# A change to a kernel

A Trainium2 kernel in raw Bass. Each change is traced through the code before it is run; then its result is given, and at the end why.

## The inputs

From the reference program:

~~~python
D_MODEL = 1024
BATCH = 1
SEQ = 1024
DEPTH = 2
GRID_W = 64
CTX_LEN = 256
D_MIX = 1024
HEAD_DIM = 64
EPS = 1e-6
A_GROUPS = 4
A_WIDTH = A_GROUPS * HEAD_DIM
CHUNK = 128
B_HEADS = 8
B_KV_HEADS = 2
B_GROUP = B_HEADS // B_KV_HEADS
B_WIDTH = B_HEADS * HEAD_DIM
B_KV_WIDTH = B_KV_HEADS * HEAD_DIM
Q_BLOCK = 128
ATTN_SCALE = HEAD_DIM ** -0.5
ROPE_THETA = 10000.0
HALF_ROT = HEAD_DIM // 2
ROPE_FREQS = HALF_ROT // 2
C_HEADS = 4
C_WIDTH = C_HEADS * HEAD_DIM
M_CHUNK = 128
F_BIAS_LO = 3.0
F_BIAS_HI = 6.0
SPLIT_SIZES = (A_WIDTH, A_WIDTH, A_WIDTH,
               B_WIDTH, B_KV_WIDTH, B_KV_WIDTH, B_WIDTH,
               C_WIDTH, C_WIDTH, C_WIDTH, C_WIDTH, C_WIDTH, 4 * C_HEADS)
D_IN = 3 * A_WIDTH + 2 * B_WIDTH + 2 * B_KV_WIDTH + 5 * C_WIDTH + 4 * C_HEADS
DEPTH_2 = 1
GLA_HEADS = 4
GLA_DK = 128
GLA_DV = 256
GLA_RANK = 16
GLA_TAU = 16.0
GLA_CHUNK = 64
GLA_QK = GLA_HEADS * GLA_DK
GLA_V = GLA_HEADS * GLA_DV
RET_HEADS = 4
RET_DK = 128
RET_DV = 256
def setup_inputs(seed=0):
    out = dict(first_inputs(seed))
    for name, value in second_inputs(seed + 1).items():
        if name != "x":
            out[name + "_2"] = value
    return out
def setup_inputs(seed=0):
    import zlib
    import numpy as np
    out = dict(_drawn_inputs(seed))
    spreads = {}
    factors = {'b_s': 8.0,
     'g_q': 8.0,
     'g_k': 8.0,
     'g_head': 5.52,
     'b_router_group_2': 3.547,
     'b_router_expert_2': 3.763}
    for name, (base, spread) in spreads.items():
        noise = np.random.default_rng([zlib.crc32(name.encode()), seed]).standard_normal(out[name].shape)
        drawn = base * np.exp(spread * noise) if base else spread * noise
        out[name] = __import__('jax').numpy.asarray(drawn.astype(out[name].dtype))
    for name, factor in factors.items():
        out[name] = (out[name] * factor).astype(out[name].dtype)
    return out
~~~

## The kernel

This version passes the check below. Parts that the changes do not touch are left out, as marked.

~~~python
from contextlib import ExitStack
import numpy as np
import concourse.bass as bass
from concourse import mybir
F32 = mybir.dt.float32
I32 = mybir.dt.int32
U32 = mybir.dt.uint32
ALU = mybir.AluOpType
ACT = mybir.ActivationFunctionType
AX = mybir.AxisListType.X
NC_T = 2
NL_T = 8
NT = NC_T + NL_T
T = NT * 128
ARENA = 53200
# ... lines 16 to 24 left out
        self.sem, self.step, self.n, self.at, self.counted = sem, step, 0, {}, False
    def by(self, *key):
        self.n += self.step
        assert self.at.setdefault(key, self.n) == self.n, key
        return self.sem, self.step
    def of(self, *key):
        return self.sem, (self.at[key] if self.counted else self.at.get(key, 1))
# ... lines 32 to 38 left out
    def seq(self, e, ins):
        self.n += 1
        ins.then_inc(self.sem, 1)
        e.wait_ge(self.sem, self.n)
# ... lines 43 to 51 left out
def bc(ap, n):
    return ap.unsqueeze(len(ap.shape)).broadcast_to(list(ap.shape) + [n])
def mid(ap, n):
    p, m = ap.shape
    return ap.unsqueeze(1).broadcast_to([p, n, m])
# ... lines 57 to 59 left out
        ins = e.matmul(out, l, r, start=(i == 0), stop=(i == n - 1))
# ... lines 61 to 63 left out
        ins = e.transpose(o, i, idn)
# ... lines 65 to 71 left out
        self.arena, self.at = arena, 0
# ... lines 73 to 87 left out
    before = None
# ... lines 89 to 92 left out
        before = u
    next(before, None)
    next(before, None)
def program(nc, I, out):
    with ExitStack() as ctx:
        arena = ctx.enter_context(nc.sbuf_tensor("arena", [128, ARENA], F32))
# ... lines 99 to 106 left out
        def signal(name, step=1):
# ... lines 108 to 116 left out
        P = [psum[:, i, :] for i in range(8)]
# ... lines 118 to 123 left out
        vo, ao, go = own("vector_step"), own("scalar_step"), own("gpsimd_step")
# ... lines 125 to 133 left out
        al = Arena(arena)
# ... lines 135 to 168 left out
        acop, aexp, arst = signal("a_copied"), signal("a_exponentials"), signal("a_rstd")
        vsta, vcop, vmul = signal("v_statistics"), signal("v_copied"), signal("v_products")
        gmul = signal("g_products")
# ... lines 172 to 212 left out
        def a_setup(e):
            e.wait_ge(*const_ready())
            e.wait_ge(*vmul.of("eps"))
            for i in range(2):
                if i:
                    e.wait_ge(*vmul.of("silu", 0))
                e.activation(ctmp, cvec[:, i], ACT.Exp, scale=-1.0).then_inc(*aexp.by("silu", i))
# ... lines 220 to 257 left out
        def v_ada_mod(e, n, g, bank):
            dst = (MODs[0], MODs[1], MOD2)[n]
            e.wait_ge(*turned.of("ada", n, g))
            d_ = dst[:, 4 * g:4 * g + 4, :]
            vo.seq(e, e.tensor_reduce(d_, bank.rearrange("p (a j x) -> p a x j", a=4, j=4)[:, :, 0:2, :], AX, ALU.add))
            e.tensor_tensor(d_, d_, bc(badd[n][:, 4 * g:4 * g + 4], 2), ALU.add).then_inc(*vmul.by("ada", n, g))
        al.at = top
# ... lines 265 to 298 left out
        def v_am(e, l):
# ... lines 300 to 302 left out
            e.tensor_tensor(AM, AM, bc(gns[:, l, :], 2), ALU.mult).then_inc(*vmul.by("am", l))
        def mod_of(l):
            return (MODs[0], MODs[1], MOD2)[l]
        def a_norm_out(e, l, t, b):
# ... lines 307 to 309 left out
            for j in range(4):
                ins = e.activation(xT[:, j, tile(t)], b[:, tile(j)], ACT.Identity,
                                   bias=mod_of(l)[:, j, v:v + 1], scale=AM[:, j, v:v + 1])
# ... lines 313 to 346 left out
        al.at = keep
# ... lines 348 to 387 left out
        def pe_gm(e, l):
            if l == 0:
                pe_gm_tile(e, l, 0)
            for p in range(NT // 2 + 1):
# ... lines 392 to 400 left out
                if p:
                    if p == 1:
                        e.wait_ge(*stage_in.of("gm", l))
                    for t in gm_pair(l, p - 1):
                        x_ = vu[:, t % 4, :]
# ... lines 406 to 459 left out
        def v_gm_tile(e, l, t):
            x_ = vu[:, t % 4, :]
            v4 = x_[:, 0:256].rearrange("p (g d) -> p g d", g=4)
# ... lines 463 to 465 left out
            m = vo.did(e.tensor_tensor(t1, x_, x_, ALU.mult))
# ... lines 467 to 471 left out
            e.tensor_tensor(t1, t1, x_, ALU.mult).then_inc(*vmul.by("gmarg", l, t))
# ... lines 473 to 478 left out
            m = vo.did(e.tensor_tensor(x_, t2, x_, ALU.mult))
            yield
            e.wait_ge(*m)
            m = vo.did(e.tensor_reduce(st[:, 0:4], v4, AX, ALU.add))
# ... lines 483 to 487 left out
            m = vo.did(e.tensor_tensor(v4, v4, bc(st[:, 0:4], 64), ALU.subtract))
# ... lines 489 to 493 left out
            e.tensor_reduce(st[:, 4:8], q4, AX, ALU.add).then_inc(*vsta.by("gm", l, t))
            yield
            e.wait_ge(*arst.of("gm", l, t))
            e.tensor_tensor(v4, v4, bc(st[:, 4:8], 64), ALU.mult).then_inc(*vmul.by("gmn", l, t))
# ... lines 498 to 508 left out
            m = vo.did(e.tensor_tensor(t4, t4, x_[:, 256:512], ALU.mult))
# ... lines 510 to 515 left out
            e.tensor_tensor(q4, P[4 + t % 2][:, 0:256].rearrange("p (g d) -> p g d", g=4), bc(bsT, 64), ALU.add
# ... lines 517 to 529 left out
        al.at = keep
# ... lines 531 to 538 left out
        def qk_parts(t, kind):
            n = 2 if kind == "k" else 8
            x_ = KV[:, t, 0:128] if kind == "k" else qs[:, t % 4, :]
            y_, z_, st = t1b[:, t % 2, 0:64 * n], t2b[:, t % 2, 0:64 * n], stb[:, t % 2, 0:n]
            return n, x_, y_, z_, st
# ... lines 544 to 576 left out
        def a_qk(e, l):
            def norm(t, kind):
                n, x_, y_, z_, st = qk_parts(t, kind)
# ... lines 580 to 612 left out
        def g_qk(e, l):
            def part(t, kind):
                n, x_, y_, z_, st = qk_parts(t, kind)
# ... lines 616 to 619 left out
                e.tensor_tensor(y_, x_, x_, ALU.mult).then_inc(*gmul.by("sq", l, t, kind))
                yield
                if t >= NC_T:
                    x5 = x_.rearrange("p (h r s f) -> p h r s f", h=n, r=2, s=2)
                    z5 = z_.rearrange("p (h r s f) -> p h r s f", h=n, r=2, s=2)
# ... lines 625 to 627 left out
                    for r in range(2):
                        for s in range(2):
                            ins = e.tensor_tensor(z5[:, :, r, s, :], x5[:, :, r, 1 - s, :], mid(s5[:, r, s, :], n), ALU.mult)
# ... lines 631 to 637 left out
        def v_qk(e, l):
            e.wait_ge(*qk_in.of("qk", l))
            def part(t, kind):
                n, x_, y_, z_, st = qk_parts(t, kind)
                x3 = x_.rearrange("p (h d) -> p h d", h=n)
                y3 = y_.rearrange("p (h d) -> p h d", h=n)
                e.wait_ge(*gmul.of("sq", l, t, kind))
                e.tensor_reduce(st, y3, AX, ALU.add).then_inc(*vsta.by("qk", l, t, kind))
                yield
                e.wait_ge(*arst.of("qk", l, t, kind))
                m = vo.did(e.tensor_tensor(x3, x3, bc(st, 64), ALU.mult))
                yield
                e.wait_ge(*m)
                ins = e.tensor_tensor(x3, x3, mid(gqk[:, 0 if kind == "q" else 1, :], n), ALU.mult)
                if t >= NC_T:
# ... lines 653 to 655 left out
                    m = vo.did(e.tensor_tensor(y3, x3, mid(rope[:, t - NC_T, 0:64], n), ALU.mult))
# ... lines 657 to 659 left out
                    ins = e.tensor_tensor(x_, y_, z_, ALU.add)
# ... lines 661 to 714 left out
        al.at = mark
# ... lines 716 to 748 left out
        def pe_att(e, l):
# ... lines 750 to 783 left out
            for u in range(len(units) + 3):
                if u < len(units):
# ... lines 786 to 789 left out
                    for r, a_, b_ in score_parts(l, u):
                        if (r, a_, n) == (1, 0, T):
                            e.wait_ge(*prod.of("scores", l, u, 0, T))
                        ins = e.matmul(att_scores(l, u, r)[:, a_:b_], qT[64 * r:64 * r + 64, h // 2, tile(t)],
                                       kT[64 * r:64 * r + 64, h // 4, a_:b_], start=True, stop=True)
                        if (r, b_) in ((0, T), (0, n - 256), (1, 256), (1, T)) or n < T:
                            ins.then_inc(*prod.by("scores", l, u, r, b_))
# ... lines 797 to 819 left out
        def v_att(e, l):
            units, last = att_units(l), None
            for u in range(len(units) + 3):
                if u < len(units):
                    st = sts[:, u % 6, :]
                    if att_tiles(l, u) == NT:
                        e.wait_ge(*prod.of("scores", l, u, 1, T))
                        vo.seq(e, e.tensor_reduce(st[:, 3:4], S5[:, 1536:2560], AX, ALU.max))
                        e.wait_ge(*prod.of("scores", l, u, 0, 1024))
                        e.wait_ge(*prod.of("scores", l, u, 1, 256))
                        vo.seq(e, e.tensor_reduce(st[:, 0:2], P[2].rearrange("p (r n) -> p r n", r=2), AX, ALU.max))
                        for r in (1, 0):
                            if r == 0:
                                vo.seq(e, e.tensor_reduce(st[:, 2:3], S5[:, 0:1024], AX, ALU.max))
                            e.tensor_scalar(st[:, 2 + r:3 + r], st[:, 2 + r:3 + r], st[:, r:r + 1], -0.125, ALU.max, ALU.mult
                                            ).then_inc(*vsta.by("att", l, u, r))
                    else:
                        e.wait_ge(*prod.of("scores", l, u, 0, 256))
                        e.wait_ge(*prod.of("scores", l, u, 1, 256))
                        for r in (1, 0):
                            vo.seq(e, e.tensor_reduce(st[:, 2 + r:3 + r], att_scores(l, u, r), AX, ALU.max))
# ... lines 841 to 848 left out
                if x >= 0:
# ... lines 850 to 857 left out
                    e.tensor_reduce(att2, y4.rearrange("p r k d -> p r d k"), AX, ALU.add).then_inc(*vmul.by("att", l, x))
# ... lines 859 to 866 left out
        def a_att(e, l):
            units = att_units(l)
            for u in range(len(units) + 2):
# ... lines 870 to 874 left out
                if u < len(units):
                    n, st = att_tiles(l, u) * 128, sts[:, u % 6, :]
                    if u > 1:
                        e.wait_ge(*turned.of("P", l, u - 2, att_tiles(l, u - 2) // 2 - 1))
                    for r in (1, 0):
                        e.wait_ge(*vsta.of("att", l, u, r))
                        e.activation(Pm[:, u % 2, r * n:(r + 1) * n], att_scores(l, u, r), ACT.Exp, bias=st[:, 2 + r:3 + r],
                                     scale=0.125, accum_out=st[:, 4 + r:5 + r]).then_inc(*aexp.by("att", l, u, r))
# ... lines 883 to 894 left out
        al.at = keep
# ... lines 896 to 906 left out
        al.at = chunk_end
# ... lines 908 to 913 left out
        al.at = top
# ... lines 915 to 929 left out
        def rows4(d):
            return slice(32 * d, 32 * d + 4)
# ... lines 932 to 1019 left out
        def a_ml(e, l):
# ... lines 1021 to 1036 left out
            for p, t in enumerate(ML4):
                e.wait_ge(*proj.of("ml4", l, t))
                e.activation(kc(t), P[p % 2][:, 0:256].rearrange("p (a b) -> p a b", a=2), ACT.Copy, scale=0.125
# ... lines 1040 to 1042 left out
                if p == 0:
                    e.wait_ge(*vsta.of("lf", l))
                    ao.seq(e, e.activation(B, LF, ACT.Abs))
                    ao.seq(e, e.activation(B, B, ACT.Exp, scale=-1.0))
                    e.activation(B, B, ACT.Ln, bias=1.0).then_inc(*aexp.by("soft", l))
# ... lines 1048 to 1074 left out
        def v_gate_rows(e, l):
# ... lines 1076 to 1080 left out
            vo.seq(e, e.scalar_tensor_tensor(LF, LF, 0.0, B, ALU.min, ALU.subtract))
            for d in range(2):
                r = rows4(d)
                def view(ap, a_, b_):
                    return ap[r, b_ - 1:a_ - 1 if a_ else None:-1] if d else ap[r, a_:b_]
# ... lines 1086 to 1090 left out
                for a_, b_ in ((0, NC_T * 128), (NC_T * 128, T)):
                    vo.seq(e, e.tensor_tensor_scan(view(M_, a_, b_), view(LILF[:, 1, :], a_, b_), view(LILF[:, 0, :], a_, b_),
                                                   init, ALU.add, ALU.max))
                    init = M_[r, a_:a_ + 1] if d else M_[r, b_ - 1:b_]
            vo.seq(e, e.tensor_tensor(Wd, LI, B, ALU.subtract))
            e.tensor_tensor(NM, B, M, ALU.subtract).then_inc(*vsta.by("nm", l))
            e.wait_ge(*vsta.of("nm", l))
        def v_gate_ends(e, l):
            e.wait_ge(*gmul.of("stack", l))
            for d in range(2):
                r = rows4(d)
                to, frm, m3 = by_chunk(stack[r, :]), by_chunk(NM[r, :]), by_chunk(M[r, :])
                if d == 0:
                    e.tensor_copy(to[:, 0, :], frm[:, 0, :])
                    e.tensor_tensor(to[:, 1:NT, :], frm[:, 1:NT, :], bc(m3[:, 0:NT - 1, 127], 128), ALU.add)
                else:
# ... lines 1107 to 1109 left out
                    e.tensor_tensor(to[:, NC_T:NT - 1, :], frm[:, NC_T:NT - 1, :], bc(m3[:, NC_T + 1:NT, 0], 128), ALU.add)
                ins = e.tensor_tensor(by_chunk(stack[64 + 32 * d:68 + 32 * d, :]), by_chunk(Wd[r, :]),
                                      bc(frm[:, :, 0 if d else 127], 128), ALU.add)
            ins.then_inc(*vsta.by("stack", l))
            e.wait_ge(*vsta.of("stack", l))
            for d in range(2):
                r = rows4(d)
                ends = by_chunk(stack[r, :])[:, :, 0 if d else 127]
                ins = e.tensor_tensor(dx[r], bc(ends, 4), mid(ident[r, 32 * d:32 * d + 4], NT), ALU.mult)
# ... lines 1119 to 1138 left out
        def a_gate_cols(e, l):
# ... lines 1140 to 1147 left out
            for d in range(2):
                e.activation(colM[:, :, d, :], m3[:, :, 32 * d:32 * d + 4], ACT.Exp, scale=-1.0)
# ... lines 1150 to 1155 left out
        def g_kw(e, l, q):
# ... lines 1157 to 1162 left out
            e.tensor_tensor(kw[:, q % 4, :].rearrange("p (a h n) -> p a h n", a=2, h=2),
                            kc(c).rearrange("p a (h n) -> p a h n", h=2),
                            bc(colA[:, c, 2 + d, :].rearrange("p (a h) -> p a h", a=2), 64), ALU.mult
# ... lines 1166 to 1183 left out
        def v_inc(e, l, q):
# ... lines 1185 to 1189 left out
            for j in range(2):
                js = slice(65 * j, 65 * j + 65)
# ... lines 1192 to 1201 left out
        def g_arg(e, l, n):
            for d in range(2):
# ... lines 1204 to 1206 left out
                e.tensor_tensor(a3, a3, mid(mneg[:, d, :], 4), ALU.add).then_inc(*gmul.by("arg", l, d, n))
        def a_arg(e, l, n):
            c = tiles_of(l)[n]
            for d in range(2):
# ... lines 1211 to 1213 left out
                for h in range(4):
                    ins = e.activation(Dm[:, d, tile(h)], NMb[:, d, tile(h)], ACT.Exp, bias=colW[:, c, d, h:h + 1])
# ... lines 1216 to 1249 left out
        def v_scores(e, l, n):
# ... lines 1251 to 1254 left out
            for d in range(2):
                s = psum[:, 6:8, 260:390] if d else psum[:, 2:4, 256:386]
                ins = e.tensor_tensor(nd[:, d, :].rearrange("p (j r n) -> p r j n", j=2, r=2),
                                      s.rearrange("p r (j n) -> p r j n", j=2),
                                      bc(colA[:, c, d, :].rearrange("p (j r) -> p r j", r=2), 65), ALU.mult)
# ... lines 1260 to 1265 left out
        def v_heads(e, l, n):
            c, s_ = tiles_of(l)[n], scst[:, n % 2, 0:8]
# ... lines 1268 to 1273 left out
            vo.seq(e, e.scalar_tensor_tensor(s_, n8[:, :, 64], -1.0, n8[:, :, 64], ALU.mult, ALU.max))
            vo.seq(e, e.tensor_tensor(s_, s_, colM[:, c].rearrange("p d h -> p (d h)"), ALU.max))
            vo.seq(e, e.reciprocal(s_, s_))
            vo.seq(e, e.tensor_tensor(n8[:, :, 0:64], n8[:, :, 0:64], bc(s_, 64), ALU.mult))
# ... lines 1278 to 1281 left out
        def v_head_norm(e, l, n):
            e.wait_ge(*gmul.of("sq", l, n))
            e.tensor_reduce(scst[:, n % 2, 8:12], sqb.rearrange("p (h n) -> p h n", h=4), AX, ALU.add
# ... lines 1285 to 1288 left out
        def g_heads(e, l, n):
# ... lines 1290 to 1296 left out
            go.seq(e, e.tensor_tensor(H3, H3, bc(scst[:, n % 2, 8:12], 64), ALU.mult))
# ... lines 1298 to 1338 left out
        def v_gate_diag(e, l, n):
# ... lines 1340 to 1343 left out
            for q in range(2):
# ... lines 1345 to 1347 left out
                e.tensor_tensor(dg[:, q], mid(ident, 4), bc(cols, 128), ALU.mult).then_inc(*vsta.by("gate_row", l, n, q))
# ... lines 1349 to 1478 left out
        def a_out(e, l):
# ... lines 1480 to 1486 left out
            def stats(key, t, src, s_):
# ... lines 1488 to 1490 left out
                e.activation(sqo, src, ACT.Square, accum_out=s_).then_inc(*arst.by(key + "s", l, t))
            def root(key, t, s_):
                e.wait_ge(*arst.of(key + "s", l, t))
                a_inv_root(e, s_, 1024).then_inc(*arst.by(key, l, t))
# ... lines 1495 to 1607 left out
        al.at = top
        xnT_2 = al(8, T)
        mask_at = al.at - 1024
        lmask, AF = al(8, 128), al(8)
        work = al.at
        OT, Yc = al(8, 1024), al(8, 1024)
        ret_work = al.at
# ... lines 1615 to 1617 left out
        al.at = work
        BF, BB, VT, KT, QT = [0, 0], [0, 0], [0, 0], [0, 0], [0, 0]
# ... lines 1620 to 1623 left out
        E, KF, KDF, KDB = al(T), al(2, 128), al(2, 128), al(2, 128)
# ... lines 1625 to 1650 left out
        def due(g, slots, after=0):
            return [(h, i) for h in range(4) for i, s in enumerate(slots) if SLOTS * h + s + after == g]
        def due_next(g, slots, after=0):
            first, later = slots
# ... lines 1655 to 1670 left out
        def sp_gla_const(e):
            sp_gg_weights(e, 0)
            e.wait_ge(*turned.of("norm", 2, 0, 1))
            e.dma_start(lmask, I["k_lmask"]).then_inc(*stage_in.by("lmask"))
# ... lines 1675 to 1697 left out
        LR_COLS = [slice(128 * NC_T, 128 * NC_T + 512), slice(0, 128 * NC_T), slice(128 * NC_T + 512, T)]
# ... lines 1699 to 1718 left out
        def pe_gla_z(e, h, i):
            d, n = divmod(i, 3)
            a_, b_ = COLS3[n]
# ... lines 1722 to 1729 left out
            e.matmul(z_bank(h, i)[:, 0:b_ - a_], WLR[:, d, :], LRT[:, a_:b_], start=True, stop=True).then_inc(*proj.by("z", h, i))
        def a_gla_z(e, h, i):
# ... lines 1732 to 1734 left out
            e.activation((BF, BB)[d][h % 2][:, a0:a1], z_bank(h, i)[:, 0:a1 - a0], ACT.Identity, bias=bz[:, 4 * d + h:4 * d + h + 1]
                         ).then_inc(*acop.by("z", h, i))
        def a_gla_soft(e, h, i):
            d, n = divmod(i, 3)
            if n == 0:
# ... lines 1740 to 1744 left out
                ao.seq(e, e.activation(E, (BF, BB)[d][h % 2], ACT.Abs))
            elif n == 1:
                ao.seq(e, e.activation(E, E, ACT.Exp, scale=-1.0))
            else:
                e.activation(E, E, ACT.Ln, bias=1.0).then_inc(*aexp.by("soft", h, d))
        def v_gla_decay(e, h, i):
            d, n = divmod(i, 3)
            b_ = (BF, BB)[d][h % 2]
            if n == 0:
                e.wait_ge(*aexp.of("soft", h, d))
                vo.seq(e, e.tensor_scalar(b_, b_, 0.0, 0.0625, ALU.min, ALU.mult))
                vo.seq(e, e.scalar_tensor_tensor(E, E, -0.0625, b_, ALU.mult, ALU.add))
                return
            for c in range(5 * n - 5, 5 * n):
                v_, e_ = b_[:, tile(c)], E[:, tile(c)]
                if d:
                    v_, e_ = v_[:, ::-1], e_[:, ::-1]
                ins = e.tensor_tensor_scan(v_, ones, e_, 0.0, ALU.mult, ALU.add)
# ... lines 1763 to 1768 left out
        def a_gla_end(e, h, i):
            b_, order = BB[h % 2], back_order()
            if i == 0:
                a_gla_dec(e, h, 1)
            for n in range(5 * i, min(5 * i + 5, NT - 1)):
                c = order[n]
                ins = e.activation(E[:, tile(c)], b_[:, tile(c)], ACT.Exp, scale=-1.0, bias=b_[:, 128 * c:128 * c + 1])
# ... lines 1776 to 1812 left out
        def a_gla_tile(e, h, f):
# ... lines 1814 to 1821 left out
            if t >= NC_T:
                ins = e.activation(tmb[:, f % 2, 0:128], b[:, 0:128], ACT.Copy, scale=float(128 ** -0.5))
# ... lines 1824 to 1866 left out
        def a_gla_forth_end(e, h, c):
            b_ = BF[h % 2]
# ... lines 1869 to 1874 left out
            e.activation(KF[:, c % 2, :], b_[:, tile(c)], ACT.Exp, scale=-1.0, bias=b_[:, 128 * c + 127:128 * c + 128]
# ... lines 1876 to 1923 left out
        def v_gla_differences(e, h, hf, n):
            f4, b4, q4, k4, rf, rb_ = gla_level(h, hf, n)
            qk_free(e, h, hf, n)
            e.tensor_tensor(q4[:, :, 1, :], f4[:, :, 1, :], rf, ALU.subtract)
            e.tensor_tensor(k4[:, :, 0, :], rf, f4[:, :, 0, :], ALU.subtract).then_inc(*vsta.by("level", h, hf, n))
        def g_gla_differences(e, h, hf, n):
# ... lines 1930 to 1932 left out
            e.tensor_tensor(q4[:, :, 0, :], b4[:, :, 0, :], rb_, ALU.subtract)
            e.tensor_tensor(k4[:, :, 1, :], rb_, b4[:, :, 1, :], ALU.subtract).then_inc(*gmul.by("level_arg", h, hf, n))
# ... lines 1935 to 1968 left out
        def v_gla_scores(e, h, s):
            hf, n = s // 8, s % 8 - 1
            ac3 = gla_half(h, hf)[4]
            if n < 0:
                e.wait_ge(*prod.of("diagonal", h, hf))
                if not (h or hf):
                    e.wait_ge(*stage_in.of("lmask"))
                e.tensor_tensor(ac3, P[0].rearrange("p (c t) -> p c t", c=4),
                                lmask[:, 7, :].unsqueeze(1).broadcast_to([128, 4, 128]), ALU.mult
# ... lines 1978 to 1981 left out
            e.copy_predicated(ac3, lmask[:, n, :].bitcast(I32).unsqueeze(1).broadcast_to([128, 4, 128]),
# ... lines 1983 to 2192 left out
        al.at = ret_work
# ... lines 2194 to 2260 left out
        al.at = ret_work
# ... lines 2262 to 2265 left out
        lm = lmask.rearrange("p a b -> p (a b)")
# ... lines 2267 to 2318 left out
        def a_ret_in(e, h):
            order = back_order()
            for p in range(NT + 1):
                if p < NT:
# ... lines 2323 to 2329 left out
                    ins = e.activation(tmr[:, i, 128:256], P[i][:, 128:256], ACT.Copy, scale=float(128 ** -0.5))
# ... lines 2331 to 2343 left out
        def v_ret_in(e, h):
            order = back_order()
            vo.seq(e, e.memset(Sfr[:, 0, :], 0.0))
            for p in range(NT + 1):
# ... lines 2348 to 2351 left out
                if NC_T <= p < NT:
# ... lines 2353 to 2355 left out
                    e.tensor_tensor(ty.rearrange("p (a d) -> p a d", a=2), tmr[:, i, :].rearrange("p (a d) -> p a d", a=2),
                                    mid(rope2[:, i, 0:128], 2), ALU.mult).then_inc(*vsta.by("ret_rope", h, p))
# ... lines 2358 to 2469 left out
        def v_ret_out(e, h):
            e.wait_ge(*stage_in.of("ret", h))
            v_ret_scores(e, h, NC_T)
            for c in range(NC_T, NT):
                i = c % 2
                g_, o_, s1, s2 = ggr[:, i, :], tmr[:, i, :], rst2[:, 4 * i:4 * i + 1], rst2[:, 4 * i + 1:4 * i + 2]
# ... lines 2476 to 2478 left out
                v_logsig(e, g_, gzr[:, i, :], g_).then_inc(*vsta.by("ret_gate", h, c))
                e.wait_ge(*aexp.of("ret_gates", h, c))
                e.tensor_tensor(g_, gzr[:, i, :], g_, ALU.mult).then_inc(*vmul.by("ret_gate", h, c))
# ... lines 2482 to 2489 left out
                e.scalar_tensor_tensor(o_, o_, s2, g_, ALU.mult, ALU.mult).then_inc(*vmul.by("ret_o", h, c))
# ... lines 2491 to 2519 left out
        def g_ret_out(e, h):
# ... lines 2521 to 2523 left out
            for c in range(NC_T, NT):
# ... lines 2525 to 2527 left out
                e.tensor_tensor(QFr[:, i, :].rearrange("p (d t) -> p d t", d=2), mid(qTr[:, ts], 2), rqd, ALU.mult
# ... lines 2529 to 2551 left out
        al.at = ret_work
# ... lines 2553 to 2625 left out
        def a_out2(e):
# ... lines 2627 to 2632 left out
            for t in range(NL_T + 1):
                if t >= 2:
                    a_logits(e, t - 2)
                if t:
                    u = t - 1
                    e.wait_ge(*turned.of("hn", u, 0))
                    for j in range(4):
                        ins = e.activation(OT[:, j, tile(u)], P[4][:, tile(j)], ACT.Identity,
                                           bias=MOD2[:, 24 + j, 0:1], scale=AF[:, j:j + 1])
                    ins.then_inc(*acop.by("hn", u))
                if t < NL_T:
                    s_ = ss2[:, t:t + 1]
# ... lines 2645 to 2647 left out
                    e.activation(sq2, XO[:, t, :], ACT.Square, accum_out=s_).then_inc(*arst.by("out2s", t))
                    e.wait_ge(*arst.of("out2s", t))
                    a_inv_root(e, s_, 1024).then_inc(*arst.by("out2", t))
# ... lines 2651 to 2660 left out
        def v_out2(e):
# ... lines 2662 to 2669 left out
            for t in range(NL_T + 1):
# ... lines 2671 to 2688 left out
                if t < NL_T:
                    s_ = ss2[:, t:t + 1]
                    e.wait_ge(*arst.of("out2", t))
                    e.tensor_scalar(Yc[:, t, :], XO[:, t, :], s_, None, ALU.mult).then_inc(*vmul.by("hn", t))
# ... lines 2693 to 2700 left out
        def v_choose(e, a, b):
            n = b - a
            def step(ins):
                vo.seq(e, ins)
            def pick_first(oh, val, vmax, m, r_, t_):
                step(e.tensor_tensor(oh, val, bc(vmax, m), ALU.is_equal))
                step(e.tensor_tensor(oh, oh, mid(r_, n), ALU.mult))
                step(e.tensor_reduce(t_, oh, AX, ALU.max))
                step(e.tensor_tensor(oh, oh, bc(t_, m), ALU.is_equal))
            ts = slice(a, b)
            gl, el, g_, x_ = LG[:, ts, 0:4], LG[:, ts, 4:36], go_[:, ts], gx[:, ts]
            m1, m2, oh1, oh2, s_ = em[:, ts], em2[:, ts], OH[:, 0, ts], OH[:, 1, ts], s8[:, :, ts]
            e.wait_ge(*vmul.of("logits", b - 1))
            step(e.tensor_reduce(s_[:, 0], gl, AX, ALU.max))
            pick_first(g_, gl, s_[:, 0], 4, rev[:, 0:4], s_[:, 1])
            e.tensor_tensor(x_, gl, bc(s_[:, 0], 4), ALU.subtract).then_inc(*vsta.by("gx", a))
            step(e.tensor_scalar(g_, g_, -1.0, 1e30, ALU.add, ALU.mult))
            step(e.tensor_copy(m2, el))
            step(e.tensor_tensor(m1.rearrange("p t (g x) -> p (t g) x", g=4), m2.rearrange("p t (g x) -> p (t g) x", g=4),
                                 bc(g_.rearrange("p t g -> p (t g)"), 8), ALU.add))
            step(e.tensor_reduce(s_[:, 4], m1, AX, ALU.max))
            pick_first(oh1, m1, s_[:, 4], 32, rev[:, 4:36], s_[:, 5])
            step(e.scalar_tensor_tensor(m2, oh1, -3e30, m1, ALU.mult, ALU.add))
            step(e.tensor_reduce(s_[:, 6], m2, AX, ALU.max))
            pick_first(oh2, m2, s_[:, 6], 32, rev[:, 4:36], s_[:, 7])
            step(e.tensor_tensor(MS[:, ts], oh1, oh2, ALU.add))
            if a == 0:
                step(e.memset(PS[:, 0, :], 0.0))
            for t in range(a, b):
                ins = e.tensor_tensor(PS[:, t + 1, :], PS[:, t, :], MS[:, t, :], ALU.add)
                if t < b - 1:
                    step(ins)
# ... lines 2733 to 2739 stand in the diff
        al.at = ret_work + 4104
        wr, br, rev, tri, iota, tokid, tk, thr = al(8, 36), al(36), al(36), al(128), al(128), al(8), al(2, 8), al(16)
        rb, dl, LG, go_, gx, PS = al(2, 36), al(2, 36), al(8, 36), al(8, 4), al(8, 4), al(9, 32)
        foldb = al(32)
        late = al.at
        BL, SL, dg3 = al(16, 32), al(16, 128), lmask
        assert al.at <= ret_work + 8192
        al.at = late + 512
        em, em2, OH, MS, lgT, foldl = al(8, 32), al(8, 32), al(2, 8, 32), al(8, 32), al(128), al(36)
        assert al.at <= ret_work + 8192
        al.at = ret_work
        guO, XG = al(2, 4096), al(3, 1024)
        sg = [al(256) for _ in range(2)]
        xg = [XG[:, i, :] for i in range(3)] + [Yc[:, 1, :]]
        sl = sel4.rearrange("p a b -> p (a b)")
        s8, ints = sl[:, 0:96].rearrange("p (a b) -> p a b", a=12), sl[:, 96:264].bitcast(I32)
        sidx, gidx, widx, base = ints[:, 0:32], ints[:, 32:64], ints[:, 64:96], ints[:, 96:168]
        w12 = s8[:, 9:11, :]
        at_gu, at_dn = [wslot_at + 4096 * i for i in range(3)], [work + 2048 * i for i in range(4)]
        at_xgu, at_xdn = [ret_work, ret_work + 4096], [work + 8192 + 6144, mask_at]
        first_gu = wat[("gu", 0)]
        def sp_route(e):
            e.dma_start(br, I["b_router"].partition_broadcast(128)).then_inc(*stage_in.by("b_router"))
            e.dma_start(rev, I["k_rev"]).then_inc(*stage_in.by("k_rev"))
            e.dma_start(tri, I["k_tri"]).then_inc(*stage_in.by("k_tri"))
            e.dma_start(iota, I["k_iota"]).then_inc(*stage_in.by("k_iota"))
            e.dma_start(tokid, I["k_tokid"]).then_inc(*stage_in.by("k_tokid"))
            e.dma_start(wr, I["w_router"]).then_inc(*stage_in.by("route"))
        def pe_route(e):
            b = P[4]
            e.wait_ge(*vsta.of("chosen", 5))
            e.wait_ge(*vcop.of("hn", NL_T - 1))
            e.matmul(b[:, 0:256], tri, MS.rearrange("p t x -> p (t x)"), start=True, stop=False)
            e.matmul(b[:, 0:256], ones, PS[:, 0:8, :].rearrange("p t x -> p (t x)"), start=False, stop=True)
            ins = e.matmul(b[:, 256:288], ones, PS[:, 8, :], start=True, stop=True)
            ins.then_inc(*prod.by("ranks"))
            e.wait_ge(*vsta.of("gate_row3"))
# ... lines 2777 to 2784 stand in the diff
            ins.then_inc(*prod.by("slots"))
            e.wait_ge(*acop.of("slots"))
            e.matmul(P[3][:, 0:NB], slT, foldb, start=True, stop=True).then_inc(*prod.by("slotsT"))
        def a_route(e):
            e.wait_ge(*vsta.of("gx", 0))
            e.wait_ge(*vsta.of("gx", 5))
            e.activation(gx, gx, ACT.Exp).then_inc(*aexp.by("gx"))
            e.wait_ge(*vsta.of("second"))
            e.activation(s8[:, 8, :], s8[:, 8, :], ACT.Exp).then_inc(*aexp.by("second"))
# ... lines 2794 to 2799 stand in the diff
            e.memset(lgT, 0.0).then_inc(*gmul.by("lgT"))
            for at, dst in (((at_gu[first_gu:] + at_gu[:first_gu], at_dn), rb), ((at_xgu, at_xdn), dl)):
                for i in range(2):
                    m = len(at[i])
                    for a in range(m):
                        ins = e.memset(dst[:, i, :].rearrange("p (a b) -> p a b", b=m)[:, :, a], float(at[i][a]))
            ins.then_inc(*gmul.by("places"))
            e.memset(XG, 0.0)
            e.wait_ge(*gmul.of("places"))
            go.seq(e, e.tensor_tensor(dl, dl, rb, ALU.subtract))
            e.wait_ge(*stage_in.of("route"))
# ... lines 2811 to 2816 stand in the diff
            g_gather(e, 0)
            g_gather(e, 1)
        def v_weights(e):
            def step(ins):
                vo.seq(e, ins)
            step(e.reciprocal(s8[:, 3, :], s8[:, 2, :]))
            e.wait_ge(*aexp.of("second"))
            step(e.tensor_scalar(s8[:, 9, :], s8[:, 8, :], 1.0, None, ALU.add))
            step(e.reciprocal(s8[:, 9, :], s8[:, 9, :]))
            step(e.tensor_tensor(s8[:, 9, :], s8[:, 9, :], s8[:, 3, :], ALU.mult))
            step(e.tensor_tensor(s8[:, 10, :], s8[:, 9, :], s8[:, 8, :], ALU.mult))
        def v_route(e):
            def step(ins):
                vo.seq(e, ins)
            step(e.tensor_reduce(foldb, ident.rearrange("p (j x) -> p x j", j=4), AX, ALU.add))
            v_logits(e, NL_T - 1)
            v_choose(e, 5, 8)
            e.tensor_tensor(s8[:, 8, :], s8[:, 6, :], s8[:, 4, :], ALU.subtract).then_inc(*vsta.by("second"))
            for j in range(8):
# ... lines 2836 to 2845 stand in the diff
            step(e.tensor_tensor_scan(Xi, nx, zero, 0.0, ALU.add, ALU.add))
            step(e.tensor_tensor_scan(Fi, fr, zero, 0.0, ALU.add, ALU.add))
            step(e.tensor_tensor(xst, Xi, nx, ALU.subtract))
# ... lines 2849 to 2866 stand in the diff
            step(e.tensor_reduce(s_, tmp, AX, ALU.add))
            step(e.tensor_scalar(g_, b_, 2.0, None, ALU.is_ge))
# ... lines 2869 to 2882 stand in the diff
            step(e.tensor_reduce(xe, cmp, AX, ALU.add))
            e.wait_ge(*prod.of("slotsT"))
            step(e.tensor_scalar(gs[:, 2, :], P[3][:, 0:NB], 0.0, 4096.0, ALU.is_equal, ALU.mult))
            step(e.scalar_tensor_tensor(gs[:, 0, :], P[3][:, 0:NB], -1.0, gs[:, 2, :], ALU.add, ALU.add))
            step(e.tensor_scalar(gs[:, 1, :], gs[:, 0, :], 1024.0, -1024.0, ALU.is_ge, ALU.mult))
            step(e.tensor_tensor(gs[:, 1, :], gs[:, 1, :], gs[:, 0, :], ALU.add))
            e.tensor_copy(ints[:, 0:64].rearrange("p (a b) -> p a b", a=2), gs[:, 0:2, :]).then_inc(*vsta.by("rows"))
            step(e.tensor_scalar(FX, iota[:, 0:32], nF, None, ALU.mult))
            step(e.tensor_tensor(cmp, mid(FX, 32), bc(rq, 32), ALU.is_lt))
            step(e.tensor_reduce(vx, cmp, AX, ALU.add))
            step(e.scalar_tensor_tensor(vx, vx, nF, rq, ALU.mult, ALU.subtract))
            step(e.tensor_scalar(vx, vx, nX, None, ALU.is_lt))
            step(e.tensor_tensor(vx, vx, fr, ALU.mult))
            step(e.tensor_scalar(wf, vx, -8192.0, 8192.0, ALU.mult, ALU.add))
            step(e.scalar_tensor_tensor(wf, xe, 128.0, wf, ALU.mult, ALU.add))
            step(e.tensor_scalar(wf, wf, tokid[:, 0:1], None, ALU.add))
            step(e.tensor_copy(widx, wf))
            step(e.tensor_tensor(bs[:, :, 0:32], mid(vx, 2), dl[:, :, 0:32], ALU.mult))
# ... lines 2901 to 2903 left out
            step(e.tensor_reduce(s8[:, 2, :], gx, AX, ALU.add))
# ... lines 2905 to 2908 left out
        def sp_experts(e):
            freed = [proj.of("merge_m", "br", 1, 7), proj.of("out2", 7, 0), proj.of("out2", 7, 1)]
            e.wait_ge(*proj.of("logits", NL_T - 1))
            for n in range(NB):
# ... lines 2913 to 2918 left out
                e.dma_start(arena[:, at_dn[n % 4]:at_dn[n % 4] + 2048], I["w_dn"][tile(n), :]).then_inc(*dn_in[n % 4].by(n))
# ... lines 2920 to 2931 left out
        def g_further_down(e, n):
            if n >= 2:
                e.wait_ge(*prod.of("down", n - 2, 1))
            e.indirect_dma_start(arena[:, at_xdn[n % 2]:at_xdn[n % 2] + 2048], None, I["w_dn"], rows_of(widx, n),
# ... lines 2936 to 2960 left out
        def pe_up(e, n):
            gu, x_, b = weight(("gu", n), 512), xb[n % 2], P[2 + n % 2]
# ... lines 2963 to 2969 left out
            for k in range(8):
                if n == 0 and k == 4:
                    pe_turn(e, 1)
                e.matmul(b[0:64, :], x_[:, k, 0:64], arena[:, bass.ds(at + 512 * k, 512)], start=(k == 0), stop=(k == 7))
                ins = e.matmul(b[64:128, :], x_[:, k, 64:128], gu[:, k, :], start=(k == 0), stop=(k == 7))
# ... lines 2975 to 2981 left out
        def pe_down(e, n):
# ... lines 2983 to 2987 left out
            for g in range(2):
                if n:
                    e.wait_ge(*vcop.of("down", n - 1, g))
                for f in range(2):
                    o = 1024 * f + 512 * g
                    e.matmul(P[5 + g][0:64, :], hT[i][:, f, 0:64], arena[:, bass.ds(at + o, 512)], start=(f == 0), stop=(f == 1))
                    ins = e.matmul(P[5 + g][64:128, :], hT[i][:, f, 64:128], arena[:, dn + o:dn + o + 512],
# ... lines 2995 to 3007 left out
        def a_turn(e, n):
# ... lines 3009 to 3011 left out
            for j in range(4):
                ins = e.activation(xb[n % 2][:, j, :], P[0][:, tile(j)], ACT.Identity, bias=MOD2[:, 24 + j, 0:1],
                                   scale=AF[:, j:j + 1])
            ins.then_inc(*acop.by("x", n))
        def a_experts(e):
            a_turn(e, 0)
            a_turn(e, 1)
            for n in range(NB + 1):
                if n < NB:
# ... lines 3021 to 3023 left out
                    e.activation(sg[n % 2], P[2 + n % 2][:, 0:256], ACT.Exp, scale=-1.0).then_inc(*aexp.by("up", n))
# ... lines 3025 to 3080 left out
        def a_final(e):
            for i in range(NL_T + 2):
                if i < NL_T:
                    e.wait_ge(*y1_in[i].of(i))
                    e.activation(Yc[:, i, :], Yc[:, i, :], ACT.Copy, scale=w12[:, 0, i:i + 1]).then_inc(*acop.by("first", i))
                if 1 <= i <= NL_T:
                    t = i - 1
                    e.wait_ge(*vmul.of("final_x", t))
                    ao.seq(e, e.activation(sq3, Yc[:, t, :], ACT.Square, accum_out=ss3[:, t:t + 1]))
# ... lines 3090 to 3240 left out
def second_inputs(r, x):
# ... lines 3242 to 3249 left out
    gq, gk, gv, gg, lf, lb, rq, rk, rv, rg, mg, mr = part
    q, v = [slice(h * 128, (h + 1) * 128) for h in range(4)], [slice(h * 256, (h + 1) * 256) for h in range(4)]
    r["w_gla"] = _groups(w, [np.concatenate([gq[q[h]], gk[q[h]], gv[v[h]]]) for h in range(4)])
    r["w_gg"] = _groups(w, [gg[v[h]] for h in range(4)])
    r["w_ret"] = _groups(w, [np.concatenate([rq[q[h]], rk[q[h]], rv[v[h]]]) for h in range(4)])
# ... lines 3255 to 3277 left out
def _constants():
# ... lines 3279 to 3296 left out
    row, col = (tok // 64).astype(np.float32), (tok % 64).astype(np.float32)
    f = (np.float32(10000.0) ** (-np.arange(16, dtype=np.float32) / np.float32(16))).astype(np.float32)
    tab = np.zeros((1024, 128), np.float32)
    for n, p in enumerate((row, col)):
# ... lines 3301 to 3309 left out
    for n, p in enumerate((row, col)):
# ... lines 3311 to 3340 left out
def _inputs(x):
# ... lines 3342 to 3347 left out
    w_in = [[] for _ in W1]
# ... lines 3349 to 3370 left out
def _flat(r):
    out = {}
    for k, v in r.items():
        if isinstance(v, list):
            out.update(_flat({f"{k}_{i}": a for i, a in enumerate(v)}))
# ... lines 3376 to 3378 left out
def _named(r, nc, prefix=""):
    out = {}
    for k, v in (r.items() if isinstance(r, dict) else enumerate(r)):
        name = f"{prefix}{k}"
        if isinstance(v, (dict, list)):
            out[k] = _named(v, nc, name + "_")
# ... lines 3385 to 3397 left out
~~~

## The check

Each version is built for the chip and then run in the instruction-level simulator with its race detector on. The run must end, and the outputs must be finite and agree with the reference within bounds. A version can fail by a data race, a semaphore race, a deadlock, NaN or inf, wrong values, a read of memory that it has not written, or a refusal by the build. The simulator fills memory that was never written with NaN and refuses most reads of bytes that still belong to an earlier tile.

## Change 1, to the kernel above

~~~diff
--- before.py
+++ after.py
@@ -2733,7 +2733,7 @@
             ins.then_inc(*vsta.by("chosen", a))
             e.wait_ge(*vsta.of("chosen", a))
         al.at = ret_work
-        R, C, nx, fr, Xi, Fi, xst, rq, xe, vx, wf, zero, FX = al(8, 32), *[al(32) for _ in range(12)]
+        nx, fr, Xi, Fi, xst, rq, xe, vx, wf, zero, FX = [al(32) for _ in range(11)]
         pj, bs, gs, tmp, cb, cx = al(10, 16), al(2, 36), al(3, 32), al(16, 32), al(16, 15), al(32, 14)
         slT, cmp = al(128), al(32, 32)
         assert al.at <= ret_work + 4096
@@ -2777,8 +2777,9 @@
             for j in range(8):
                 ins = e.matmul(P[6 + j // 4][:, tile(j % 4)], ones, dg3[:, j, :], start=True, stop=True)
             ins.then_inc(*prod.by("gate_row3"))
+            e.wait_ge(*vmul.of("slots"))
             for hf in range(2):
-                e.wait_ge(*vmul.of("slots", hf))
+                e.wait_ge(*acop.of("masks", 2 * hf + 1))
                 for n in range(8 * hf, 8 * hf + 8):
                     j = n % 4
                     ins = e.matmul(P[5][32 * j:32 * j + 32, 0:128], BL[:, n, :], SL[:, n, :], start=(n < 4), stop=(n >= 12))
@@ -2794,6 +2795,11 @@
             e.wait_ge(*prod.of("gate_row3"))
             for g in range(2):
                 e.activation(gtr3[:, half(g)], P[6 + g], ACT.Copy)
+            for i in range(4):
+                s_ = SL[:, 4 * i:4 * i + 4, :]
+                e.wait_ge(*gmul.of("offsets", i))
+                ao.seq(e, e.activation(s_, s_, ACT.Abs))
+                e.activation(s_, s_, ACT.Relu, bias=1.0, scale=-1.0).then_inc(*acop.by("masks", i))
             e.wait_ge(*prod.of("slots"))
             e.activation(slT, P[5][:, 0:128], ACT.Copy).then_inc(*acop.by("slots"))
         def g_route(e):
@@ -2811,6 +2817,11 @@
             for j in range(2):
                 e.tensor_scalar(tk[:, j, :], tokid, 1.0 + 1024 * j, None, ALU.add)
             e.tensor_scalar(thr, iota[:, 0:16], 64.0, 64.0, ALU.mult, ALU.add).then_inc(*gmul.by("tables"))
+            e.wait_ge(*vsta.of("row"))
+            row = pj[:, 8, :]
+            for i in range(4):
+                ns = slice(4 * i, 4 * i + 4)
+                e.tensor_tensor(SL[:, ns], mid(iota, 4), bc(row[:, ns], 128), ALU.subtract).then_inc(*gmul.by("offsets", i))
             for t in range(NL_T):
                 e.wait_ge(*hn_out[t].of(t))
             e.wait_ge(*vsta.of("rows"))
@@ -2836,10 +2847,22 @@
                 ins = e.tensor_scalar(dg3[:, j, :], ident, MOD2[:, 40 + j, 0:1], None, ALU.mult)
             ins.then_inc(*vsta.by("gate_row3"))
             step(e.memset(zero, 0.0))
+            r_, e_, x_, b_, q_, s_, g_, d_, row, z_ = [pj[:, n, :] for n in range(10)]
+            OHf = OH.rearrange("p j t x -> p (j t) x")
+            tmp2, OH2 = tmp.rearrange("p (j t) x -> p j (t x)", j=2), OH.rearrange("p j t x -> p j (t x)")
+            for j in range(2):
+                ins = e.tensor_scalar(e_[:, 8 * j:8 * j + 8], s8[:, 5 + 2 * j, :], -1.0, 32.0, ALU.mult, ALU.add)
+            step(ins)
             e.wait_ge(*gmul.of("tables"))
             e.wait_ge(*prod.of("ranks"))
-            step(e.tensor_copy(R, P[4][:, 0:256].rearrange("p (t x) -> p t x", t=8)))
-            step(e.tensor_copy(C, P[4][:, 256:288]))
+            R, C = P[4][:, 0:256], P[4][:, 256:288]
+            step(e.tensor_tensor(tmp2, OH2, mid(R, 2), ALU.mult))
+            step(e.tensor_reduce(r_, tmp, AX, ALU.add))
+            step(e.tensor_tensor(cb, bc(r_, 15), mid(thr[:, 0:15], 16), ALU.is_ge))
+            step(e.tensor_reduce(b_, cb, AX, ALU.add))
+            step(e.scalar_tensor_tensor(row, b_, -64.0, r_, ALU.mult, ALU.add))
+            step(e.tensor_scalar(z_, b_, 0.0, 64.0, ALU.is_equal, ALU.mult))
+            e.tensor_tensor(row, row, z_, ALU.add).then_inc(*vsta.by("row"))
             step(e.tensor_tensor(cx, bc(C, 14), mid(thr[:, 1:15], 32), ALU.is_gt))
             step(e.tensor_reduce(nx, cx, AX, ALU.add))
             step(e.tensor_scalar(fr, C, 64.0, None, ALU.is_le))
@@ -2849,18 +2872,8 @@
             nX, nF = Xi[:, 31:32], zero[:, 0:1]
             step(e.tensor_scalar(nF, Fi[:, 31:32], 1.0, None, ALU.max))
             step(e.tensor_scalar(FX, Fi, 1.0, nX, ALU.add, ALU.mult))
-            r_, e_, x_, b_, q_, s_, g_, d_, row, z_ = [pj[:, n, :] for n in range(10)]
-            OHf = OH.rearrange("p j t x -> p (j t) x")
-            tmp2, OH2 = tmp.rearrange("p (j t) x -> p j (t x)", j=2), OH.rearrange("p j t x -> p j (t x)")
-            step(e.tensor_tensor(tmp2, OH2, mid(R.rearrange("p t x -> p (t x)"), 2), ALU.mult))
-            step(e.tensor_reduce(r_, tmp, AX, ALU.add))
-            for j in range(2):
-                ins = e.tensor_scalar(e_[:, 8 * j:8 * j + 8], s8[:, 5 + 2 * j, :], -1.0, 32.0, ALU.mult, ALU.add)
-            step(ins)
             step(e.tensor_tensor(tmp, OHf, mid(xst, 16), ALU.mult))
             step(e.tensor_reduce(x_, tmp, AX, ALU.add))
-            step(e.tensor_tensor(cb, bc(r_, 15), mid(thr[:, 0:15], 16), ALU.is_ge))
-            step(e.tensor_reduce(b_, cb, AX, ALU.add))
             step(e.scalar_tensor_tensor(q_, b_, -1.0, x_, ALU.add, ALU.add))
             step(e.tensor_scalar(q_, q_, nF, None, ALU.mult))
             step(e.tensor_tensor(tmp, mid(FX, 16), bc(q_, 32), ALU.is_le))
@@ -2869,14 +2882,8 @@
             step(e.tensor_tensor(d_, s_, e_, ALU.subtract))
             step(e.tensor_tensor(d_, d_, g_, ALU.mult))
             step(e.tensor_tensor(s_, e_, d_, ALU.add))
-            step(e.scalar_tensor_tensor(row, b_, -64.0, r_, ALU.mult, ALU.add))
-            step(e.tensor_scalar(z_, b_, 0.0, 64.0, ALU.is_equal, ALU.mult))
-            step(e.tensor_tensor(row, row, z_, ALU.add))
             step(e.tensor_tensor(BL, mid(iota[:, 0:32], 16), bc(s_, 32), ALU.is_equal))
-            step(e.tensor_tensor(BL, BL, bc(tk.rearrange("p j t -> p (j t)"), 32), ALU.mult))
-            for hf in range(2):
-                ns = slice(8 * hf, 8 * hf + 8)
-                e.tensor_tensor(SL[:, ns], mid(iota, 8), bc(row[:, ns], 128), ALU.is_equal).then_inc(*vmul.by("slots", hf))
+            e.tensor_tensor(BL, BL, bc(tk.rearrange("p j t -> p (j t)"), 32), ALU.mult).then_inc(*vmul.by("slots"))
             step(e.tensor_scalar(rq, Fi, nX, None, ALU.mult))
             step(e.tensor_scalar(FX, Xi, nF, None, ALU.mult))
             step(e.tensor_tensor(cmp, mid(FX, 32), bc(rq, 32), ALU.is_lt))
~~~

### Trace

1. Hunks in order.
   - Scratch list: `R` and `C` lose their SBUF tiles; 11 tiles of 32 words remain at `ret_work`.
   - `pe_route`: one wait on `vmul.of("slots")`, plus `acop.of("masks", 2 * hf + 1)` per half.
   - `a_route`: four in-place Abs/Relu pairs on `SL` slices, signalling `acop` "masks".
   - `g_route`: waits `vsta.of("row")`, then four subtracts into `SL`, signalling `gmul` "offsets".
   - `v_route`, first part: `e_`, `r_`, `b_`, `row` and `z_` move up; `R` and `C` become views of `P[4]`; `row` signals `vsta`.
   - `v_route`, later parts: the old copies of those steps go, the two `SL` compares go, and `BL` signals `vmul` "slots" once.

2. Scratch space. The new total at `ret_work` is 11*32 = 352, then `pj` 160, `bs` 72, `gs` 96, `tmp` 512, `cb` 240, `cx` 448, `slT` 128 and `cmp` 1024. That is 3032 words against the asserted 4096. It shrinks by 288, so the assert holds.

3. `R` and `C` as PSUM operands. `tmp2 = OH2 * mid(R, 2)` has shapes [128,2,256] on both sides, with one input in PSUM. `bc(C, 14)` is compared with `thr` in SBUF, again with one PSUM input. `fr` takes `C` alone. The Trainium skill's PSUM page allows VectorE at most one PSUM tensor input per instruction, so these are legal. `e.wait_ge(*prod.of("ranks"))` precedes the first read. The later printed matmuls of `pe_route` write `P[6]`, `P[7]`, `P[5]` and `P[3]`, never `P[4]`. The next printed phase uses banks 0, 2, 3, 5 and 6; the next writer of bank 4 stands in unprinted lines.

4. Does the mask arithmetic replace `is_equal`? `SL = iota - row`, then Abs, then Relu(1 - |x|). With integer columns and rows this gives 1 at equality and 0 at distance 1 or more. For row 5: column 5 gives 1, columns 4 and 6 give 0. The Abs is awaited through `ao.seq` before the Relu reads it. An immediate `bias=1.0` with ACT already appears in `e.activation(E, E, ACT.Ln, bias=1.0)`. The values are right if the inputs stay intact.

5. Do the waits close a cycle? VectorE reaches "row" after `gmul` "tables" and `prod` "ranks". GpSimd increments "tables" before it waits on `vsta.of("row")`. ScalarE waits for "gate_row3", then offsets 0..3, and emits masks 0..3. TensorE waits for `vmul` "slots", then masks 1 and masks 3, and emits "slots"; ScalarE copies `slT`, TensorE emits "slotsT", and VectorE goes on to "rows". GpSimd's wait on "rows" comes after all its offsets. The chain runs forward only.

6. Semaphore keys. "slots" is now registered once under `vmul` with no index and awaited in the same form. "masks" i is registered for 0..3, and 1 and 3 are awaited. "offsets" i matches on both sides. Each counter is advanced by its own engine in program order, so no mismatch appears.

7. Moved scalars. `e_` reads `s8[:, 5]` and `s8[:, 7]`, which `v_choose` wrote with `step` before this point. `tmp`, `cb` and `row` are written by VectorE before their reads, each through `step`. `row` is written under `.then_inc(*vsta.by("row"))` after `z_` is stepped, and GpSimd waits for exactly that. The `e_` write now comes before the "tables" and "ranks" waits, as the `zero` memset in the same scratch region already did; the earlier tenants' last accesses are not printed.

8. Where do the new early `SL` writes land? The layout code gives `late = al.at; BL, SL, dg3 = al(16, 32), al(16, 128), lmask`. So `BL` fills `late` to `late+512` and `SL` fills `late+512` to `late+2560`. Then `al.at = late + 512` and `em, em2, OH, MS, lgT, foldl = al(8, 32), al(8, 32), al(2, 8, 32), ...`. That places `em` at `late+512`, `em2` at `late+768`, `OH` at `late+1024` to `late+1536`, and `MS` at `late+1536`. `SL` therefore lies over `OH` by design.
   - Slice i=0 of `SL` covers `late+512..1024`: `em` and `em2`.
   - Slice i=1 covers `late+1024..1536`: exactly `OH`.
   - Slice i=2 covers `late+1536..2048`: `MS`, `lgT` and part of `foldl`.

9. Which readers of the covered tiles come after "row"? `em` and `em2` are last read in the printed lines by `v_choose`, earlier on VectorE. `MS` is read by the `tri` matmul, and "ranks" has been awaited before "row". `OH` is different. Its first use, `tmp2 = OH2 * R`, is before "row". Its second stays after: `step(e.tensor_tensor(tmp, OHf, mid(xst, 16), ALU.mult))`, with `OHf = OH.rearrange(...)`. Between them stand `cx`, `nx`, `fr`, the scans `Xi` and `Fi`, `xst`, `nF` and `FX`, all on VectorE.

10. Does anything hold GpSimd back from slice 1 until that read? GpSimd waits only on `vsta.of("row")`, then issues slices 0 and 1 in succession with no further wait. ScalarE's Abs and Relu on slice 1 wait only on "offsets" 1. VectorE, before the `OHf` multiply, waits on nothing from GpSimd or ScalarE beyond "tables". The write and the read are unordered in both directions. The removed form had VectorE itself write `SL` last, after the `OHf` product, so queue order and `step` covered the alias; that ordering went with the move.

11. Size of the effect. After "row", VectorE still has about ten awaited instructions before the `OHf` read, while GpSimd needs one 512-element subtract before the overwriting one. The likely interleaving overwrites `OH` with `iota - row` first, spoiling `x_`, hence `q_`, `s_` and the slots. Whichever lands first, the pair is a race.

12. Weighing. The PSUM operands, mask arithmetic, wait chain and space hold on the printed lines. The unordered pair is GpSimd's `SL[:, 4:8]` write (and ScalarE's in-place rewrite) against VectorE's `OHf` read of the same bytes, present on every schedule. Wrong routing values would follow, but the race detector should meet the access first. The forecast is a data race.

Verdict before the run: it fails with a data race (chance of passing: 4 in 100).

### Result

The version failed with a data race.

~~~text
RaceCondition: Single-core race (core 0)
READ(arena) without proper synchronization with prior op WRITE(arena) which is Activation instruction #2912, but this READ is only synchronized with Activation instructions through #2905.
Prior Instruction I-30566 : ACT Activation wait:S[g_products]>=497 out=[dt.float32@arena_set+47872:[[53200, 128], [1, 512]]] in=[dt.float32@arena_set+47872:[[53200, 128], [1, 512]], 0, 1, 0] func=ActivationFunctionType.Abs  update:S[scalar_step]++1
Current Instruction I-23697 : DVE TensorTensor wait:S[vector_step]>=845 out=[dt.float32@arena_set+41952:[[53200, 128], [1, 512]]] in=[dt.float32@arena_set+47872:[[53200, 128], [1, 512]], dt.float32@arena_set+41400:[[53200, 128], [0, 16], [1, 32]]] op=AluOpType.mult  update:S[vector_step]++1
~~~

## Why change 1 failed

Another version passed the same check. Against the failing version:

~~~diff
--- before.py
+++ after.py
@@ -2742,7 +2742,7 @@
         rb, dl, LG, go_, gx, PS = al(2, 36), al(2, 36), al(8, 36), al(8, 4), al(8, 4), al(9, 32)
         foldb = al(32)
         late = al.at
-        BL, SL, dg3 = al(16, 32), al(16, 128), lmask
+        BL, dg3 = al(16, 32), lmask
         assert al.at <= ret_work + 8192
         al.at = late + 512
         em, em2, OH, MS, lgT, foldl = al(8, 32), al(8, 32), al(2, 8, 32), al(8, 32), al(128), al(36)
@@ -2750,6 +2750,7 @@
         al.at = ret_work
         guO, XG = al(2, 4096), al(3, 1024)
         sg = [al(256) for _ in range(2)]
+        SL = arena[:, ret_work + 8192:ret_work + 10240].rearrange("p (a b) -> p a b", a=16)
         xg = [XG[:, i, :] for i in range(3)] + [Yc[:, 1, :]]
         sl = sel4.rearrange("p a b -> p (a b)")
         s8, ints = sl[:, 0:96].rearrange("p (a b) -> p a b", a=12), sl[:, 96:264].bitcast(I32)
~~~

The change moves the writes of `SL` from VectorE to GpSimd ("offsets") and ScalarE ("masks") and starts them at `vsta.of("row")`. But `SL` lies over `OH`: `BL, SL, dg3 = al(16, 32), al(16, 128), lmask` puts `SL` at `late + 512`, and `OH`, after `em` and `em2`, starts at `late + 1024`, which is slice 1 of `SL`. VectorE still has to read `OH` after "row", in `tensor_tensor(tmp, OHf, mid(xst, 16), ALU.mult)`, and nothing makes the writers wait for it.

The message names this pair: the Abs I-30566 writes 512 words at 47872, and the DVE multiply I-23697 reads the same 512, with `xst` at 41400 and `tmp` at 41952. The subtract into that slice is equally unordered.

Before the change VectorE wrote `SL` itself, after the multiply, which `step` had completed.

The repair drops `SL` from the `late` layout and places it at `ret_work + 8192`, over the first 2048 words of `XG`. That removes the overlap with `OH`: a cure. The printed gathers come after "rows", hence after the matmuls that read `SL`.

A chip would be harmed: the Trainium skill's architecture page says engines run in parallel and synchronize only through semaphores, so `OH` can be overwritten before the read (not run).

The trace in hindsight. The forecast was right. Steps 8 to 10 decided it: the layout puts slice 1 on `OH`, and no wait covers the later `OHf` read. Recounted, 47872 minus 41272 gives 6600, the offset of slice 1 from `ret_work`; `xst` and `tmp` fit too.

Two slips. Step 8 says slice 2 covers "part of foldl": `foldl` ends at `late+1956`, so it covers all of it. Step 11 says "about ten awaited instructions": the printed ones are eight (`cx`, `nx`, `fr`, `Xi`, `Fi`, `xst`, `nF`, `FX`).

Step 3 left the next writer of bank 4, and step 7 earlier tenants, to unprinted lines. The repaired version keeps the PSUM operands, mask arithmetic and wait chain and passes, which settles those for the simulator.

To carry over. When a write moves from the engine that also reads an aliased tile to other engines, compute both tiles' offsets and check that the new writer's wait comes after the last read of the old tile, not merely after the value it consumes.
